# A change to a kernel

A Trainium2 kernel in raw Bass. Each change is traced through the code before it is run; then its result is given, and at the end why.

## The inputs

From the reference program:

~~~python
D_MODEL = 1024
BATCH = 1
SEQ = 256
DEPTH = 2
N_HEADS = 16
HEAD_DIM = D_MODEL // N_HEADS
D_FF = ((8 * D_MODEL // 3 + 127) // 128) * 128
CONV_WIDTH = 3
CHUNK = 64
Q_BLOCK = 128
N_A_LAYERS = DEPTH // 2
N_B_LAYERS = DEPTH - N_A_LAYERS
RMS_EPS = 1e-6
FORGET_BIAS = 3.0
N_MIXERS = 2
N_ATTN_LAYERS = (DEPTH + 1) // 2
N_REC_LAYERS = DEPTH // 2
HEAD_DIM_2 = 64
N_HEADS_2 = D_MODEL // HEAD_DIM_2
N_KV_HEADS = 2
GROUP = N_HEADS_2 // N_KV_HEADS
ATTN_WIDTH = N_HEADS_2 * HEAD_DIM_2
KV_WIDTH = N_KV_HEADS * HEAD_DIM_2
ATTN_IN = 2 * ATTN_WIDTH + 2 * KV_WIDTH
WINDOW = 128
ATTN_BLOCK = 128
ROPE_THETA = 500000.0
ROPE_DIM = HEAD_DIM_2 // 4
REC_HEADS = 8
REC_KEY_DIM = 128
REC_VALUE_DIM = D_MODEL // REC_HEADS
FORGET_DIM = REC_HEADS * REC_KEY_DIM
REC_WIDTH = REC_HEADS * REC_VALUE_DIM
REC_IN = 2 * FORGET_DIM + 2 * REC_WIDTH
REC_CHUNK = 32
NORM_EPS = 1e-6
_drawn_inputs = setup_inputs
def setup_inputs(seed=0):
    out = dict(first_inputs(seed))
    for name, value in second_inputs(seed + 1).items():
        if name != "x":
            out[name + "_2"] = value
    return out
def setup_inputs(seed=0):
    import zlib
    import numpy as np
    out = dict(_drawn_inputs(seed))
    spreads = {}
    factors = {'pre_norm_w_2': 3.141,
     'post_norm_w_2': 4.831,
     'attn_sinks_2': 5.254,
     'rec_lb_logits_2': 2.802,
     'rec_gnorm_w_2': 27.207,
     'attn_b_out_2': 8.0}
    for name, (base, spread) in spreads.items():
        noise = np.random.default_rng([zlib.crc32(name.encode()), seed]).standard_normal(out[name].shape)
        drawn = base * np.exp(spread * noise) if base else spread * noise
        out[name] = __import__('jax').numpy.asarray(drawn.astype(out[name].dtype))
    for name, factor in factors.items():
        out[name] = (out[name] * factor).astype(out[name].dtype)
    return out
~~~

## The kernel

This version passes the check below. Parts that the changes do not touch are left out, as marked.

~~~python
from contextlib import ExitStack
import numpy as np
import concourse.bass as bass
from concourse import mybir
F32 = mybir.dt.float32
F32R = mybir.dt.float32r
BF16 = mybir.dt.bfloat16
I32 = mybir.dt.int32
I8 = mybir.dt.int8
ALU = mybir.AluOpType
ACT = mybir.ActivationFunctionType
AX = mybir.AxisListType
P = 128
D = 1024
T = 256
TT = T // P
KT = D // P
H = 16
DH = D // H
FF = 2816
NJ = FF // 256
KVW = 128
REC_H = 8
EPS = 1e-6
QSCALE = DH ** -0.5
# ... lines 26 to 32 left out
PLAN = [("sb_qk0", "F", 4), ("sb_v0", "wide", 1), ("sb_qk1", "F", 4), ("sb_v1", "wide", 1), ("sb_o", "o", 2), ("ffn0", "ffn", NJ),
        ("fox_q", "T", 2), ("fox_k0", "F", 2), ("fox_v0", "wide", 1), ("fox_k1", "F", 2), ("fox_v1", "wide", 1), ("fox_o", "o", 2), ("ffn1", "ffn", NJ),
# ... lines 35 to 39 left out
U0, E0 = {}, {}
V_FREED, S_FREED = [], []
_u = _v = _s = 0
for _name, _kind, _n in PLAN:
    U0[_name], E0[_name] = _u, len(V_FREED)
    _u += UNITS_OF[_kind] * _n
    if _kind != "o":
        for _c in range(_n):
# ... lines 48 to 51 left out
            S_FREED.append(_s)
# ... lines 53 to 60 left out
def build(nc, stream, pvec, post_g, x_in, wf, bf, b_in, b_out, sinks, gnorm, pos, out):
    with ExitStack() as ctx:
        def sb(name, shape, dt=F32):
            return ctx.enter_context(nc.sbuf_tensor(name, shape, dt))
        def sem(name):
            return ctx.enter_context(nc.semaphore(name))
# ... lines 67 to 77 left out
        vt = sb("vt", [P, TT, D])
# ... lines 79 to 110 left out
        psC = ctx.enter_context(nc.psum_tensor("psC", [P, 4, 512], F32))
        psD = ctx.enter_context(nc.psum_tensor("psD", [P, 4, 512], F32))
        psD_rows = psD[:, :, :].rearrange("p (t b) n -> p t (b n)", t=TT)
# ... lines 114 to 125 left out
        lo_done = sem("lo_done")
        unit_done = sem("unit_done")
        chunk_freed_v = sem("chunk_freed_v")
        chunk_freed_s = sem("chunk_freed_s")
# ... lines 130 to 165 left out
        sz = {n: sem(f"stick_{n}") for n in ("logit", "ln", "kept", "cleared", "split", "later", "exp", "prob", "out", "ohi", "olo")}
        sm = [{n: sem(f"{s}_{n}") for n in ("logit", "max", "exp", "norm", "turned", "pT", "out", "gated", "ohi", "olo")}
# ... lines 168 to 171 left out
        gate = {n: sem(f"gate_{n}") for n in ("z", "tanh", "made")}
        ffn = [{n: sem(f"ffn{i}_{n}") for n in ("upper", "lower", "added", "scaled", "centre", "tap1", "gate", "up", "gelu", "g", "g_hi", "g_lo")} for i in range(2)]
        rec = {n: sem(f"rec_{n}") for n in ("bound", "bounds", "sigmoid", "silu", "cleared", "ready", "decayed", "total", "level", "cross", "crossed",
                                            "picked", "copied", "gate", "o", "osq", "sums", "omean", "oscale", "scaled", "gated", "turned", "ohi", "olo")}
        stored = sem("stored")
        block = ctx.enter_context(nc.Block())
        def region(at, n):
            return arena[:, at:at + n]
# ... lines 180 to 186 stand in the diff
        def up_bank(e, a):
            return (2 * (e % 2) + 2 + a) % 4
        st_khi, st_klo = ([heads2(o[:, :, :].rearrange("p k t -> p (k t)")[:, 5 * T:8 * T])] * 6
                          + [heads2(x[:, 768 * i:768 * i + 768]) for i in range(2)] for o, x in zip((oT_hi, oT_lo), flat))
        wf_sb = region(4608, KT * H).rearrange("p (k n) -> p k n", k=KT)
        wf_hi, wf_lo = (wf_r[:, i, :].rearrange("p (k n) -> p k n", k=KT) for i in range(2))
        ftmp = arena[0:H, 9984:10752].rearrange("p (i t) -> p i t", t=T)
        f_bias = region(3840, 384 * H).rearrange("p (h n) -> p h n", h=H)
        f_rows = nc.dram_tensor("f_rows", (H, T), F32, kind="Internal").ap()
        cv = region(0, 2048).rearrange("p (b g a t) -> p b g a t", b=2, g=2, a=2)
        ge = region(2048, 1024).rearrange("p (b n) -> p b n", b=2)
        gf = region(3072, 512)
        xs = region(3584, 1024).rearrange("p (g a t) -> p g a t", g=2, a=2)
        x_low = region(9344, 1024).rearrange("p (g a t) -> p g a t", g=2, a=2)
        qk_tok = region(2304, 2304).rearrange("p (t w) -> p t w", t=TT)
        kdup = region(4608, 512).rearrange("p (t g r d) -> p t g r d", t=TT, g=2, r=2)
        rtmp = region(5120, 1152).rearrange("p (i n d) -> p i n d", i=4, d=ROPE_HALF)
        bin_bc = region(6272, 1280)
# ... lines 205 to 207 left out
        gate_th = region(10112, 512).rearrange("p (a t) -> p a t", a=2)
        gated_t = region(10624, 512).rearrange("p (b n) -> p b n", b=2)
        half_bz = region(11136, KT)
        neg_sink = region(11144, H)
        keep_f = region(0, 2048)
        kk = region(2048, 2048)
        X = [region(4096, 2048), region(6144, 2048)]
        sc_diag = region(8192, 2048)
        sc_cross = region(10240, 1024)
# ... lines 217 to 223 left out
        cross_banks = psD[:, 2:4, :]
# ... lines 225 to 228 left out
        def window_out(p):
            return psD[:, 2 * (p % 2):2 * (p % 2) + 2, 384:512]
        def group_out(w, g):
            return psD[:, 0, :] if g == 3 else psC[:, ((3, 1, 2), (1, 3, 2))[w][g], :]
# ... lines 233 to 260 left out
        def o_bank(i, tt, c):
            if i in (0, 2, 4):
                return psC[:, 2 * tt + 1 - c, :]
            return psD[:, 2 * tt + c, :]
        def xpart(n, b):
            if n % 2:
                return psD[:, b, :]
            return psC[:, 2 * ((E_FIRST[n] + 1) % 2) + b, :] if b < 2 else psD[:, b - 2, :]
# ... lines 269 to 272 left out
        def kv_tile(k, tt):
            return (xpart(4, tt) if k < 4 else psD[:, tt, :])[:, P * (k % 4):P * (k % 4) + P]
# ... lines 275 to 277 left out
        def spread_bank(n):
            return psD[:, 0 if n % 2 else 3, 0:T]
# ... lines 280 to 320 left out
        def _(pool):
# ... lines 322 to 326 left out
            def keep(view, op, fill, base, pattern, mult):
                return nc.gpsimd.affine_select(out=view, in_=view, compare_op=op, fill=fill, base=base,
                                               pattern=pattern, channel_multiplier=mult)
# ... lines 330 to 333 left out
            keep(ident_b[:, :], ALU.not_equal, 1.0, 0, [[-1, P]], 1).then_inc(first_consts, 1)
            keep(neg_tri[:, :], ALU.is_ge, 0.0, 0, [[-1, P]], 1).then_inc(first_consts, 1)
# ... lines 336 to 347 left out
            keep(mask_level[:, 0, :], ALU.not_equal, 1.0, 0, [[-1, P]], 1).then_inc(consts_pool, 1)
            for a in (0, 256):
                keep(mask_window[:, a:a + P], ALU.is_ge, NEG, 0, [[-1, P]], 1).then_inc(consts_pool, 1)
            keep(mask_window[:, P:2 * P], ALU.is_gt, NEG, 0, [[1, P]], -1).then_inc(consts_pool, 1)
            def clear_sums(p):
                pool.wait_ge(sz["kept"], p + 1)
                for a in (0, 2 * P):
                    ins = keep(st_soft[p % 2][:, :, a:a + P], ALU.is_gt, 0.0, 0, [[0, 2], [1, P]], -1)
                ins.then_inc(sz["cleared"], 1)
# ... lines 357 to 363 stand in the diff
                clear_sums(2 * g + 1)
                clear_probs(2 * g)
                clear_probs(2 * g + 1)
            clear_group(0)
            for li, m in enumerate(LEVELS):
                half = level_view(mask_level[:, li + 1, :], m)[:, :, 1, :]
                keep(half, ALU.is_ge, 0.0, 0, [[-2 * m, P // (2 * m)], [0, m]], 1).then_inc(pool_step, 1)
                done += 1
            pool.wait_ge(pool_step, done)
            clear_group(1)
            for li, m in enumerate(LEVELS):
                half = level_view(mask_level[:, li + 1, :], m)[:, :, 1, :]
                keep(half, ALU.is_ge, 0.0, m - 1, [[2 * m, P // (2 * m)], [0, m]], -1).then_inc(consts_pool, 1)
# ... lines 377 to 394 left out
            def forget_bias():
# ... lines 396 to 401 left out
                for g in range(4):
# ... lines 403 to 406 left out
                    keep(f_bias[:, heads_, 2 * P:384], ALU.is_ge, NEG, 0, [[0, 4], [-1, P]], 1).then_inc(forget["masked"], 1)
# ... lines 408 to 429 left out
        def _(act):
# ... lines 431 to 531 left out
            def evac(name, c, dst, n):
                chunk_wait(name, c)
                act.wait_ge(row_scale, TT * n + 2)
                nc.scalar.activation(dst, bank(E0[name] + c, 1), ACT.Copy, scale=st[:, 2 * n, 4, 1:2]).then_inc(chunk_freed_s, 1)
            def rec_values(c):
                chunk_wait("rec_i", c)
                act.wait_ge(row_scale, TT * 5 + 2)
                for tt in range(TT):
                    ins = nc.scalar.activation(vt[:, tt, 512 * c:512 * c + 512], bank(E0["rec_i"] + c, tt), ACT.Copy,
                                               scale=st[:, 10, 4, tt:tt + 1])
                ins.then_inc(chunk_freed_s, 1)
            def conv_ffn(layer):
# ... lines 544 to 592 left out
                with act.Fori(0, (NJ - 5) // 2) as i:
                    for par in range(2):
                        j = 2 * i + (3 + par)
                        def split(k):
                            first = u0 + 3 * (3 + par) + k
                            split_hi(first + 6 * i, first % HL, first % RAW, i * (6 // RAW) + whole_loads(first), False)
# ... lines 599 to 608 left out
            def stick():
                s = sz
                u0 = U0["sb_qk0"]
                def soft(p):
                    act.wait_ge(s["logit"], p + 1)
                    if p >= 2:
                        act.wait_ge(s["split"], p - 1)
                    part = st_soft[p % 2]
                    settle(nc.scalar.activation(part, psD[:, 2 * (p % 2):2 * (p % 2) + 2, 0:384], ACT.Abs))
                    settle(nc.scalar.activation(part, part, ACT.Exp, scale=-1.0))
# ... lines 619 to 627 stand in the diff
                def values_evac(i):
                    e = E0[f"sb_v{i}"]
                    act.wait_ge(unit_done, u0 + 6 * i + 6)
                    act.wait_ge(row_scale, TT)
                    for tt in range(TT):
                        ins = nc.scalar.activation(vt[:, tt, 512 * i:512 * i + 512], bank(e, tt), ACT.Copy, scale=st[:, 0, 4, tt:tt + 1])
# ... lines 634 to 646 stand in the diff
                        split_to(u0 + 3 * g + 7)
                    probs(2 * g + 1)
                    split_to(u0 + 3 * g + 8)
                out_hi(3)
            def pair_exps(w, p):
                s = sm[w]
                act.wait_ge(s["max"], p + 1)
                for r in range(2):
                    i = 2 * p + r
                    for q, (a, b) in enumerate(((0, P), (P, 384))):
                        part = pair_p[p % 3][:, r, a:b]
                        ins = nc.scalar.activation(part, part, ACT.Exp, bias=nmx[:, w, i, q:q + 1], accum_out=sums[:, w, i, q:q + 1])
                if w:
                    pair = esink[:, 2 * p:2 * p + 2, :]
                    ins = nc.scalar.activation(pair, pair, ACT.Exp)
                ins.then_inc(s["exp"], 1)
            def probs_turned(w, p):
# ... lines 664 to 667 left out
                nc.scalar.activation(pair_pT[w][p % 2], psD[:, 2 * (p % 2):2 * (p % 2) + 2, 0:384], ACT.Copy).then_inc(s["pT"], 1)
            def fox():
                s = sm[0]
                u0 = U0["fox_k0"]
                def out_hi(g):
                    act.wait_ge(s["out"], g + 1)
                    nc.scalar.activation(oT_hi[:, 2 * g:2 * g + 2, :].rearrange("p k t -> p (k t)"), group_out(1, g), ACT.Copy).then_inc(s["ohi"], 1)
                def values_evac(i):
# ... lines 676 to 678 left out
                    for tt in range(TT):
                        ins = nc.scalar.activation(vt[:, tt, 512 * i:512 * i + 512], bank(e, tt), ACT.Copy, scale=st[:, 4, 4, tt:tt + 1])
                    ins.then_inc(chunk_freed_s, 1)
                for g in range(4):
                    if g == 2:
                        out_hi(1)
# ... lines 685 to 688 left out
                    if g % 2:
                        out_hi(g - 1)
# ... lines 691 to 694 left out
                out_hi(3)
            def window():
# ... lines 697 to 709 left out
                def out_hi(p):
                    act.wait_ge(s["gated"], p + 1)
                    nc.scalar.activation(oT_hi[:, p, :], gated_t[:, p % 2, :], ACT.Copy).then_inc(s["ohi"], 1)
# ... lines 713 to 728 left out
                out_hi(0)
                out_hi(1)
# ... lines 731 to 736 left out
                out_hi(2)
                out_hi(3)
# ... lines 739 to 745 left out
                out_hi(4)
                out_hi(5)
# ... lines 748 to 752 left out
                out_hi(6)
                out_hi(7)
# ... lines 755 to 791 left out
            settle(nc.scalar.activation(ftmp[:, 1, :], ftmp[:, 1, :], ACT.Exp, scale=-1.0))
# ... lines 793 to 833 left out
            def gate_silu(c):
                act.wait_ge(chunk_freed_v, V_FREED[E0["rec_z"] + c])
                act.wait_ge(chunk_freed_s, S_FREED[E0["rec_z"] + c])
# ... lines 837 to 847 left out
            def copy_blocks(n):
# ... lines 849 to 851 left out
                if m < 64:
                    for at in range(0, P, 2 * m):
                        local = at % 64 // 2
                        src = psD[at:at + m, level_bank(n), :].rearrange("p (g t) -> p g t", t=32)[:, :, local:local + m]
                        ins = nc.scalar.activation(tiles[at:at + m, :, at + m:at + 2 * m], src, ACT.Copy)
                else:
                    for h in range(2):
                        src = psD[64 * h:64 * h + 64, 0, :].rearrange("p (g t) -> p g t", t=m)
# ... lines 860 to 872 left out
            def out_squares(tt):
                act.wait_ge(rec["o"], tt + 1)
                for b in range(2):
                    at = tt * D + 512 * b
                    nc.scalar.activation(X[0][:, at:at + 512], psD[:, 2 * tt + b, :], ACT.Square).then_inc(rec["osq"], 1)
            def out_hi(b):
                for tt in range(TT):
                    act.wait_ge(rec["turned"], 2 * b + tt + 1)
                    nc.scalar.activation(oT_hi[:, 4 * b:4 * b + 4, tt * P:tt * P + P], blocks4(turned_bank(tt, b)),
                                         ACT.Copy).then_inc(rec["ohi"], 1)
# ... lines 883 to 887 left out
            out_hi(0)
# ... lines 889 to 891 left out
            out_hi(1)
# ... lines 893 to 895 left out
        def _(dve):
# ... lines 897 to 998 left out
            def post(i):
# ... lines 1000 to 1024 left out
                if i < 5:
                    dve.wait_ge(norm_gain, 2 * TT * i + 3)
                    dve.wait_ge(norm_scale, TT * i + 2)
                    first = 256 if i % 2 else P
                    for cols, signal in ((slice(0, first), first_rows), (slice(first, 512), h_new)):
# ... lines 1030 to 1048 left out
            def evac_features(name, c, dst, scale=None, signal=None, first=0):
                chunk_wait(name, c)
                for b in range(2):
                    k = 4 * (c - first) + 2 * b
# ... lines 1053 to 1063 left out
            def conv_ffn(layer):
                f, u0, e0 = ffn[layer], U0[f"ffn{layer}"], E0[f"ffn{layer}"]
                def scaled(j, up_done, first=False):
                    for g in range(2):
                        if first:
# ... lines 1069 to 1117 left out
                with dve.Fori(0, (NJ - 5) // 2) as i:
                    for par in range(2):
                        j = 2 * i + (3 + par)
                        def split(k):
                            first = u0 + 3 * (3 + par) + k
                            split_lo(first + 6 * i, first % HL, first % RAW)
# ... lines 1124 to 1133 left out
            def stick():
# ... lines 1135 to 1140 left out
                def keys(g):
                    dve.wait_ge(unit_done, u0 + stick_unit(g, 1) + 1)
                    V.tensor_tensor(kT[:, 2 * g:2 * g + 2, :], along(bank(e0 + stick_chunk(g, 1), 0)), row_bc, ALU.mult).then_inc(chunk_freed_v, 1)
                def keep(p):
                    dve.wait_ge(s["ln"], p + 1)
                    part = st_soft[p % 2]
                    V.scalar_tensor_tensor(part, psD[:, 2 * (p % 2):2 * (p % 2) + 2, 0:384], 0.0, part, ALU.max, ALU.add).then_inc(s["kept"], 1)
# ... lines 1148 to 1156 left out
                def out_lo(g):
                    dve.wait_ge(s["ohi"], g + 1)
                    hi, lo = (o[:, 2 * g:2 * g + 2, :].rearrange("p k t -> p (k t)") for o in (oT_hi, oT_lo))
                    V.tensor_tensor(lo, group_out(0, g), hi.bitcast(F32), ALU.subtract).then_inc(s["olo"], 1)
                queries(0)
                split_to(u0 + 3)
                keys(0)
                split_to(u0 + 4)
                for g in range(4):
# ... lines 1166 to 1171 stand in the diff
                    cut(2 * g)
                    if g % 2 == 0:
                        queries(g + 1)
# ... lines 1175 to 1182 stand in the diff
                    if g == 1:
                        queries(2)
                    split_to(u0 + 3 * g + 7)
                    if g == 1:
                        rope_angles()
                out_lo(3)
            def pair_max(w, p):
                s = sm[w]
# ... lines 1191 to 1196 left out
                for r in range(2):
                    i = 2 * p + r
                    for q, (a, b) in enumerate(((0, P), (P, 384))):
                        ins = V.tensor_tensor_reduce(pair_p[p % 3][:, r, a:b], psD[:, at + r, a:b],
# ... lines 1201 to 1209 left out
            def normalize(w, p):
                s = sm[w]
                pair = slice(2 * p, 2 * p + 2)
                dve.wait_ge(s["exp"], p + 1)
# ... lines 1214 to 1229 left out
            def fox():
                s = sm[0]
                u0 = U0["fox_k0"]
                def out_lo(g):
                    dve.wait_ge(s["ohi"], g + 1)
                    hi, lo = (o[:, 2 * g:2 * g + 2, :].rearrange("p k t -> p (k t)") for o in (oT_hi, oT_lo))
                    V.tensor_tensor(lo, group_out(1, g), hi.bitcast(F32), ALU.subtract).then_inc(s["olo"], 1)
                for g in range(4):
# ... lines 1238 to 1242 left out
                    if g:
                        out_lo(g - 1)
# ... lines 1245 to 1248 left out
                out_lo(3)
            heads = qk_tok.rearrange("p t (h d) -> p t h d", d=DH)
            def rope_rows(first, n, at):
                hd = heads[:, :, first:first + n, :]
# ... lines 1253 to 1261 left out
            def keys_and_values():
                e = E0["at_kv"]
                dve.wait_ge(unit_done, U0["at_kv"] + 1)
                for tt in range(TT):
                    kv, r = bank(e, tt), st[:, 8, 4, tt:tt + 1]
                    V.scalar_tensor_tensor(qk_tok[:, tt, D:D + KVW], kv[:, 0:KVW], r, bin_bc[:, D:D + KVW], ALU.mult, ALU.add)
                    ins = V.scalar_tensor_tensor(vt[:, tt, 0:KVW], kv[:, KVW:2 * KVW], r, bin_bc[:, D + KVW:D + 2 * KVW],
# ... lines 1269 to 1273 left out
                keys = qk_tok[:, :, D:D + KVW].rearrange("p t (g d) -> p t g d", g=2)
                V.tensor_copy(kdup[:, :, :, 0, :], keys)
                V.tensor_copy(kdup[:, :, :, 1, :], keys).then_inc(rope["applied"], 1)
# ... lines 1277 to 1285 left out
            def copy_turned():
                dve.wait_ge(rope["turned"], 1)
                for b in range(2):
                    V.tensor_scalar(qT[:, 2 * b:2 * b + 2, :].rearrange("p k t -> p (k t)"), psD[:, b, :], QSCALE, None, ALU.mult)
                V.tensor_copy(kT[:, 0:2, :].rearrange("p k t -> p (k t)"), psD[:, 2, :]).then_inc(rope["copied"], 1)
            def window():
# ... lines 1292 to 1307 left out
                def out_lo(p):
                    dve.wait_ge(s["ohi"], p + 1)
                    V.tensor_tensor(oT_lo[:, p, :], gated_t[:, p % 2, :], oT_hi[:, p, :].bitcast(F32), ALU.subtract).then_inc(s["olo"], 1)
# ... lines 1311 to 1328 left out
                out_lo(0)
                out_lo(1)
# ... lines 1331 to 1341 left out
                out_lo(2)
                out_lo(3)
# ... lines 1344 to 1351 left out
                out_lo(4)
                out_lo(5)
# ... lines 1354 to 1358 left out
                out_lo(6)
                out_lo(7)
# ... lines 1361 to 1422 left out
            settle(V.tensor_tensor(ftmp[:, 0, :], psD[0:H, 2, 0:T], scale_row[0:H, :], ALU.mult))
# ... lines 1424 to 1507 left out
            def pick_diagonal():
# ... lines 1509 to 1511 left out
                got = psD[:, 0:2, :].rearrange("p k n -> p (k n)").rearrange("p (g t) -> p g t", t=64)
# ... lines 1513 to 1515 left out
            def pick(n):
# ... lines 1517 to 1520 left out
                got = psD[:, level_bank(n), :].rearrange("p (g b m) -> p g b m", b=nb, m=m)
# ... lines 1522 to 1573 left out
            def out_scaled(tt):
                dve.wait_ge(rec["oscale"], tt + 1)
                for b in range(2):
                    at = tt * REC_H + 4 * b
                    V.tensor_tensor(blocks4(X[1][:, tt * D + 512 * b:tt * D + 512 * b + 512]), blocks4(psD[:, 2 * tt + b, :]),
# ... lines 1579 to 1585 left out
            def out_lo(b):
                for tt in range(TT):
                    dve.wait_ge(rec["ohi"], 2 * b + tt + 1)
                    V.tensor_tensor(oT_lo[:, 4 * b:4 * b + 4, tt * P:tt * P + P], blocks4(turned_bank(tt, b)),
                                    oT_hi[:, 4 * b:4 * b + 4, tt * P:tt * P + P].bitcast(F32), ALU.subtract).then_inc(rec["olo"], 1)
# ... lines 1591 to 1599 left out
            out_lo(0)
# ... lines 1601 to 1605 left out
            out_lo(1)
# ... lines 1607 to 1609 left out
        def _(pe):
            MM = nc.tensor.matmul
            def product3(out, lhs, rhs, start, stop):
                MM(out, lhs[0], rhs[0], start=start, stop=False, skip_group_check=True)
                MM(out, lhs[0], rhs[1], start=False, stop=False, skip_group_check=True)
                return MM(out, lhs[1], rhs[0], start=False, stop=stop, skip_group_check=True)
            def stay_warm(out, count, constant):
                for _ in range(count):
                    MM(out, constant[:, :], constant[:, :], start=True, stop=True, skip_group_check=True)
# ... lines 1619 to 1630 left out
            def turn(n):
                if n == 0:
                    pe.wait_ge(ident_made, 1)
                    stay_warm(psD[:, 3, 0:P], 7, ident)
                    for tt in range(TT):
                        transposes(0, tt, range(KT))
                    stay_warm(psD[:, 3, 0:P], 2, ident)
# ... lines 1638 to 1657 left out
            def wait_banks(e):
                if e >= 2:
                    pe.wait_ge(chunk_freed_v, V_FREED[e - 2])
                    pe.wait_ge(chunk_freed_s, S_FREED[e - 2])
# ... lines 1662 to 1673 left out
            def up_wide(u, uslot, half, e, half_done, banks_free):
# ... lines 1675 to 1677 left out
                for pair in ((0, 1), (2, 3)):
                    if half == 0 and banks_free[pair[0] // 2] is not None:
                        pe.wait_ge(*banks_free[pair[0] // 2])
                    for k in range(4):
                        kk_ = 4 * half + k
                        for a in pair:
                            MM(psC[:, up_bank(e, a), :], hi[:, k, a * P:a * P + P], xT[:, kk_, :, :].rearrange("p i t -> p (i t)"),
                               start=(kk_ == 0), stop=False, skip_group_check=True)
                        for a in pair:
                            ins = MM(psC[:, up_bank(e, a), 0:T], lo[:, k, a * P:a * P + P], xT[:, kk_, 0, :], start=False,
                                     stop=(kk_ == KT - 1), skip_group_check=True)
# ... lines 1689 to 1691 left out
            def features_first(u0, e, xt, n):
                for half in range(2):
# ... lines 1694 to 1701 left out
                    for b in range(2 * half, 2 * half + 2):
# ... lines 1703 to 1705 left out
                        for kk_ in (2 * b, 2 * b + 1):
                            x_k_wait(n, kk_)
                            k = kk_ % 4
                            for a in range(4):
                                MM(out(a), hi[:, k, a * P:a * P + P], xt[0][:, kk_, :], start=(kk_ == 0 and a % 2 == 0), stop=False,
                                   skip_group_check=True)
                                MM(out(a), lo[:, k, a * P:a * P + P], xt[0][:, kk_, :], start=False, stop=False, skip_group_check=True)
# ... lines 1713 to 1715 left out
                        for kk_ in (2 * b, 2 * b + 1):
                            k = kk_ % 4
                            for a in range(4):
                                ins = MM(out(a), hi[:, k, a * P:a * P + P], xt[1][:, kk_, :], start=False, stop=(kk_ == KT - 1),
                                         skip_group_check=True)
# ... lines 1721 to 1748 left out
            def narrow_first(u, e, xt, n):
                hi, lo = (a(u).rearrange("p (k n) -> p k n", k=KT) for a in (unit_hi, unit_lo))
                def rounded(tt, ks):
                    out, rows = bank(e, tt)[:, 0:256], slice(tt * P, tt * P + P)
                    for k in ks:
# ... lines 1754 to 1757 left out
                        MM(out, xt[0][:, k, rows], hi[:, k, :], start=(k == 0), stop=False, skip_group_check=True)
                        MM(out, xt[0][:, k, rows], lo[:, k, :], start=False, stop=False, skip_group_check=True)
                def remainders(tt, ks):
                    out, rows = bank(e, tt)[:, 0:256], slice(tt * P, tt * P + P)
                    for k in ks:
# ... lines 1763 to 1766 left out
                        ins = MM(out, xt[1][:, k, rows], hi[:, k, :], start=False, stop=(k == KT - 1), skip_group_check=True)
# ... lines 1768 to 1780 left out
            def tokens_rounded_first(u, outs, half, xt):
                hi, lo = (a(u).rearrange("p (k n) -> p k n", k=4) for a in (unit_hi, unit_lo))
                pe.wait_ge(hi_done, u + 1)
                for tt in range(TT):
                    rows = slice(tt * P, tt * P + P)
                    for k in range(4):
                        for x in xt:
                            MM(outs[tt], x[:, 4 * half + k, rows], hi[:, k, :], start=(half == k == 0 and x is xt[0]), stop=False,
                               skip_group_check=True)
                pe.wait_ge(lo_done, u + 1)
                for tt in range(TT):
                    rows = slice(tt * P, tt * P + P)
                    for k in range(4):
                        ins = MM(outs[tt], xt[0][:, 4 * half + k, rows], lo[:, k, :], start=False, stop=(half == 1 and k == 3),
                                 skip_group_check=True)
# ... lines 1796 to 1802 left out
            def quartered(u, e, xt):
# ... lines 1804 to 1815 left out
                for b in range(4):
# ... lines 1817 to 1819 left out
                    for k in (2 * b, 2 * b + 1):
                        if u == 0:
                            x_k_wait(0, k)
                        for a, out in enumerate(outs_):
                            MM(out, hi[:, k, a * P:a * P + P], xt[0][:, k, :], start=(k == 0 and a == 0), stop=False, skip_group_check=True)
                    if u == 0:
                        x_lo_wait(0, b)
                    for k in (2 * b, 2 * b + 1):
                        for a, out in enumerate(outs_):
                            MM(out, hi[:, k, a * P:a * P + P], xt[1][:, k, :], start=False, stop=False, skip_group_check=True)
                    weights_lo(b)
                    for k in (2 * b, 2 * b + 1):
                        for a, out in enumerate(outs_):
                            ins = MM(out, lo[:, k, a * P:a * P + P], xt[0][:, k, :], start=False, stop=(k == KT - 1), skip_group_check=True)
                ins.then_inc(unit_done, 1)
            def conv_ffn(layer):
# ... lines 1836 to 1838 left out
                def down_part(d, u, uslot, par, tt, c, first=False, last=False):
# ... lines 1840 to 1843 left out
                    for k in range(2):
                        ins = product3(psD[:, 2 * tt + c, :],
                                       (gT_hi[:, par, k, tt * P:tt * P + P], gT_lo[:, par, k, tt * P:tt * P + P]),
                                       (hi[:, k, 512 * c:512 * c + 512], lo[:, k, 512 * c:512 * c + 512]),
                                       start=(first and k == 0), stop=(last and k == 1))
                    return ins
                def down(d, u, uslot, par, first):
                    for tt in range(TT):
                        for c in range(2):
                            ins = down_part(d, u, uslot, par, tt, c, first)
# ... lines 1854 to 1870 left out
                with pe.Fori(0, (NJ - 5) // 2) as i:
                    for par in range(2):
                        j0 = 3 + par
                        first = u0 + 3 * j0 - 1
                        for half in range(2):
                            up_wide(first + half + 6 * i, (first + half) % HL, half, e0, f["upper"], banks_free(2 * i + j0))
                        down(2 * i + (j0 - 1), first + 2 + 6 * i, (first + 2) % HL, (j0 - 1) % 2, False)
# ... lines 1878 to 1919 left out
            def out_piece(i, u0, c, tt, tiles, first):
# ... lines 1921 to 1927 left out
                for k in tiles:
                    ins = product3(o_bank(i, tt, c), (oT_hi[:, k, rows], oT_lo[:, k, rows]), (hi[:, k % 4, :], lo[:, k % 4, :]),
                                   start=(first and k == 0), stop=(k == KT - 1))
# ... lines 1931 to 1939 left out
            def turn_probs(w, p):
                s = sm[w]
                pe.wait_ge(s["norm"], p + 1)
                for r in range(2):
                    for b in range(3):
                        cols = slice(P * b, P * b + P)
                        ins = nc.tensor.transpose(psD[:, 2 * (p % 2) + r, cols], pair_p[p % 3][:, r, cols], ident[:, :])
                ins.then_inc(s["turned"], 1)
            def pair_logits(zs, p, keys, opens=False):
                for a, b, q in ((0, P, slice(0, P)), (P, 384, slice(P, T))):
                    for r, z in enumerate(zs):
                        rows = slice(DH * r, DH * r + DH)
                        ins = MM(z[:, a:b], qT[rows, p, q], kT[rows, keys, 0:b - a], start=(opens and a == 0), stop=(a > 0),
                                 skip_group_check=True)
                return ins
            def stick():
                s = sz
                e0, u0, uo = E0["sb_qk0"], U0["sb_qk0"], U0["sb_o"]
                def logit_banks(p):
                    return [psD[:, 2 * (p % 2) + r, :] for r in range(2)]
                def logits(g):
                    pe.wait_ge(chunk_freed_v, V_FREED[e0 + stick_chunk(g, 1)])
                    for p in (2 * g, 2 * g + 1):
                        if g:
                            pe.wait_ge(s["exp"], p - 1)
                        zs = logit_banks(p)
                        for r, z in enumerate(zs):
                            rows = slice(DH * r, DH * r + DH)
                            MM(z[:, 0:T], kT[rows, p, 0:P], qT[rows, p, :], start=True, stop=False, skip_group_check=True)
                        for r, z in enumerate(zs):
                            rows = slice(DH * r, DH * r + DH)
                            ins = MM(z[:, T:384], kT[rows, p, P:T], qT[rows, p, P:T], start=False, stop=False, skip_group_check=True)
                        ins.then_inc(s["logit"], 1)
                def later(p):
                    pe.wait_ge(s["split"], p + 1)
                    for r in range(2):
                        z = psD[:, 2 * (p % 2) + r, :]
                        for part in (st_khi[p], st_klo[p]):
                            MM(z[:, 0:384], neg_tri_r[:, :], part[:, r, :], start=False, stop=False, skip_group_check=True)
                            ins = MM(z[:, P:T], neg_ones_r[:, :], part[:, r, T:384], start=False, stop=(part is st_klo[p]), skip_group_check=True)
                    ins.then_inc(s["later"], 1)
                def outs_group(g):
                    pe.wait_ge(s["prob"], 2 * g + 2)
                    pe.wait_ge(chunk_freed_s, S_FREED[E0[f"sb_v{g // 2}"]])
                    for i in range(2):
                        p, cols = 2 * g + i, group_out(0, g)[:, i * T:i * T + T]
# ... lines 1986 to 1994 stand in the diff
                    pe.wait_ge(s["olo"], p)
                def piece(c, tt, tiles):
                    return out_piece(0, uo, c, tt, tiles, True)
                def stream_piece(at):
                    i, at = at // 24, at % 24
                    if at < 16:
                        features_piece(E0[f"sb_qk{i}"] + at // 4, U0[f"sb_qk{i}"] + at // 4, at % 4)
                    else:
                        values_piece(E0[f"sb_v{i}"], U0[f"sb_v{i}"], at - 16)
                LATER = {15: 0, 19: 1, 27: 2, 31: 3, 39: 4, 43: 5}
                quartered(u0, e0, (xT_hi, xT_lo))
                quartered(u0 + 1, e0 + 1, (xT_hi, xT_lo))
                pe.wait_ge(first_consts, 2)
                pe.wait_ge(consts_act, 2)
                for at in range(8, 48):
# ... lines 2010 to 2019 stand in the diff
                        later(LATER[at])
                    stream_piece(at)
                out_ready(2)
                piece(0, 0, (0, 1))
                piece(0, 0, (2, 3))
                outs_group(2)
                piece(0, 1, (0, 1))
                piece(0, 1, (2, 3)).then_inc(unit_done, 1)
# ... lines 2028 to 2034 left out
                outs_group(3)
# ... lines 2036 to 2041 left out
            def forget_product():
                pe.wait_ge(consts_dve, 2)
                out = psD[0:H, 2, 0:T]
                for b in range(4):
                    pe.wait_ge(kv_hi_done, b + 1)
                    for k in (2 * b, 2 * b + 1):
                        MM(out, wf_hi[:, k, :], xT_hi[:, k, :], start=(k == 0), stop=False, skip_group_check=True)
                        MM(out, wf_lo[:, k, :], xT_hi[:, k, :], start=False, stop=False, skip_group_check=True)
                    pe.wait_ge(kv_lo_done, b + 1)
                    for k in (2 * b, 2 * b + 1):
                        ins = MM(out, wf_hi[:, k, :], xT_lo[:, k, :], start=False, stop=(k == KT - 1), skip_group_check=True)
                ins.then_inc(forget["product"], 1)
            def fox():
# ... lines 2055 to 2057 left out
                def keys(g, parts):
                    for part in parts:
                        features_piece(e0 + fox_chunk(g), u0 + fox_unit(g), part)
# ... lines 2061 to 2065 left out
                def logit_banks(p):
                    return [psD[:, 2 * (p % 2) + r, :] for r in range(2)]
# ... lines 2068 to 2073 left out
                def outs_group(g):
                    pe.wait_ge(s["pT"], 2 * g + 2)
                    pe.wait_ge(chunk_freed_s, S_FREED[E0[f"fox_v{g // 2}"]])
                    for i in range(2):
                        p, cols = 2 * g + i, group_out(1, g)[:, i * T:i * T + T]
                        o = [cols[DH * r:DH * r + DH] for r in range(2)]
                        first = [(2 * p + r) * DH for r in range(2)]
                        for r in range(2):
                            MM(o[r], vt[:, 0, first[r]:first[r] + DH], pair_pT[0][i][:, r, 0:T], start=(i == 0), stop=False, skip_group_check=True)
                        for r in range(2):
                            ins = MM(o[r][:, P:T], vt[:, 1, first[r]:first[r] + DH], pair_pT[0][i][:, r, T:384], start=False, stop=True,
                                     skip_group_check=True)
                    ins.then_inc(s["out"], 1)
                def piece(c, tt, tiles):
                    return out_piece(2, uo, c, tt, tiles, True)
                pe.wait_ge(kv_lo_done, 4)
                keys(0, range(4))
                keys(1, range(2))
                logits(0)
                keys(1, range(2, 4))
                vals(0, range(4))
                turn_probs(0, 0)
                turn_probs(0, 1)
# ... lines 2097 to 2105 stand in the diff
                outs_group(1)
                logits(2)
                keys(3, range(2, 4))
                out_ready(1)
                vals(1, range(4))
                turn_probs(0, 4)
                turn_probs(0, 5)
                vals(1, range(4, 6))
                logits(3)
                vals(1, range(6, 8))
# ... lines 2116 to 2130 stand in the diff
                    piece(c, 0, (4, 5))
                out_ready(4)
                for c in range(2):
                    piece(c, 0, (6,))
                last_pieces(piece, [(4, 5), (6, 7)])
            def window():
                s = sm[1]
                uz, uo = U0["at_z"], U0["at_o"]
                def gate_piece(i, part):
                    features_piece(E0["at_z"] + i, uz + i, part)
                def bias_rows(c):
                    pe.wait_ge(bias_split, 2)
                    for tt in range(TT):
                        MM(o_bank(4, tt, c), two_rows, bout[:, 512 * c:512 * c + 512], start=True, stop=False, skip_group_check=True)
                def piece(c, tt, tiles):
                    return out_piece(4, uo, c, tt, tiles, False)
                def logits(g):
# ... lines 2148 to 2151 left out
                    for p in (2 * g, 2 * g + 1):
                        zs = [psD[:, 2 * (p % 2) + r, :] for r in range(2)]
                        pair_logits(zs, p, p // 4, True).then_inc(s["logit"], 1)
                def outs_group(g):
                    pe.wait_ge(s["pT"], 2 * g + 2)
                    for p in (2 * g, 2 * g + 1):
                        home, probs, key = window_out(p), pair_pT[1][p % 2], slice((p // 4) * DH, (p // 4) * DH + DH)
                        for r in range(2):
                            MM(home[DH * r:DH * r + DH, 0, :], vt[:, 0, key], probs[:, r, 0:P], start=True, stop=True, skip_group_check=True)
                        for r in range(2):
                            MM(home[DH * r:DH * r + DH, 1, :], vt[:, 0, key], probs[:, r, P:T], start=True, stop=False, skip_group_check=True)
                        for r in range(2):
                            ins = MM(home[DH * r:DH * r + DH, 1, :], vt[:, 1, key], probs[:, r, T:384], start=False, stop=True,
                                     skip_group_check=True)
                        ins.then_inc(s["out"], 1)
# ... lines 2167 to 2185 left out
                outs_group(0)
# ... lines 2187 to 2193 left out
                outs_group(1)
# ... lines 2195 to 2205 left out
                outs_group(2)
# ... lines 2207 to 2219 left out
                outs_group(3)
# ... lines 2221 to 2252 left out
            for k in range(4):
                for tt in range(TT):
                    at = (k % 2) * T + tt * P
                    nc.tensor.transpose(psD[:, k // 2, at:at + P], qk_tok[:, tt, k * P:k * P + P], ident[:, :])
            for g in range(2):
                for tt in range(TT):
                    at = g * T + tt * P
                    ins = nc.tensor.transpose(psD[:, 2, at:at + P], kdup[:, tt, g, :, :].rearrange("p r d -> p (r d)"), ident[:, :])
# ... lines 2261 to 2267 left out
            def level_diagonal():
                pe.wait_ge(rec["ready"], 2)
                pe.wait_ge(rec["silu"], 2)
                for i in range(TT * REC_H):
                    at = 64 * (i % 8)
                    for h in range(2):
                        ins = MM(psD[64 * h:64 * h + 64, i // 8, at:at + 64], kk_tiles[i][:, 64 * h:64 * h + 64],
                                 qT[:, i // 2, P * (i % 2) + 64 * h:P * (i % 2) + 64 * h + 64], start=(i % 8 == 0), stop=True,
                                 skip_group_check=True)
                ins.then_inc(rec["level"], 1)
            def level(n):
# ... lines 2279 to 2283 left out
                for i in range(TT * REC_H):
                    for h in range(2):
                        late = query_tiles[i][:, 64 * h:64 * h + 64].rearrange("p (b two m) -> p b two m", two=2, m=m)[:, :, 1, :]
                        out = psD[64 * h:64 * h + used, level_bank(n), 32 * i:32 * i + 32].rearrange("p (b m) -> p b m", m=m)
                        ins = MM(out, kk_tiles[i][:, 64 * h:64 * h + used], late, start=(i == 0), stop=True, skip_group_check=True)
                ins.then_inc(rec["level"], 1)
            def level_last():
                pe.wait_ge(rec["decayed"], 8)
                pe.wait_ge(rec["picked"], 5)
                for i in range(8):
                    for h in range(2):
                        ins = MM(psD[64 * h:64 * h + 64, 0, 64 * i:64 * i + 64], kk_tiles[8 * h + i][:, 0:64], query_tiles[8 * h + i][:, 64:P],
                                 start=(i == 0), stop=True, skip_group_check=True)
                ins.then_inc(rec["level"], 1)
            def cross():
                pe.wait_ge(rec["copied"], 2)
                pe.wait_ge(rec["decayed"], 9)
                for g in range(REC_H):
                    ins = MM(cross_banks[:, g // 4, P * (g % 4):P * (g % 4) + P], kk_tiles[2 * g], query_tiles[2 * g + 1],
                             start=(g % 4 == 0), stop=True, skip_group_check=True)
                ins.then_inc(rec["cross"], 1)
            def outputs(tt):
                pe.wait_ge(chunk_freed_v, V_FREED[E0["rec_i"] + 1])
                pe.wait_ge(chunk_freed_s, S_FREED[E0["rec_i"] + 1])
                pe.wait_ge(rec["copied"], 3)
                pe.wait_ge(rec["crossed"], 1)
                for g in range(REC_H):
                    o = psD[:, 2 * tt + g // 4, P * (g % 4):P * (g % 4) + P]
                    s_tile = 2 * g + tt
                    ins = MM(o, sc_diag[:, P * s_tile:P * s_tile + P], vt[:, tt, P * g:P * g + P], start=(g % 4 == 0),
                             stop=(tt == 0), skip_group_check=True)
                    if tt:
                        ins = MM(o, sc_cross[:, P * g:P * g + P], vt[:, 0, P * g:P * g + P], start=False, stop=True,
                                 skip_group_check=True)
                ins.then_inc(rec["o"], 1)
            def turn_outputs(b):
                pe.wait_ge(chunk_freed_v, V_FREED[E0["rec_z"] + b])
                pe.wait_ge(chunk_freed_s, S_FREED[E0["rec_z"] + b])
# ... lines 2322 to 2426 left out
~~~

## The check

Each version is built for the chip and then run in the instruction-level simulator with its race detector on. The run must end, and the outputs must be finite and agree with the reference within bounds. A version can fail by a data race, a semaphore race, a deadlock, NaN or inf, wrong values, a read of memory that it has not written, or a refusal by the build. The simulator fills memory that was never written with NaN and refuses most reads of bytes that still belong to an earlier tile.

## Change 1, to the kernel above

~~~diff
--- before.py
+++ after.py
@@ -180,7 +180,7 @@
         def heads2(ap):
             return ap.rearrange("p (h n) -> p h n", h=2)
         st_soft = [heads2(region(768 * i, 768)) for i in range(2)]
-        st_prob = [heads2(region(1536 + 768 * i, 768)) for i in range(2)]
+        st_prob = [heads2(region(1536 + 768 * i, 768)) for i in range(4)]
         pair_p = [region(768 * i, 768).rearrange("p (h n) -> p h n", h=2) for i in range(3)]
         pair_pT = [[region(at + 768 * i, 768).rearrange("p (h n) -> p h n", h=2) for i in range(2)] for at in (2304, 8576)]
         flat = [xT[:, 4 * i:4 * i + 4].rearrange("p k i t -> p (k i t)") for i in range(2)]
@@ -357,7 +357,7 @@
             def clear_probs(p):
                 pool.wait_ge(sz["exp"], p + 1)
                 for a in (0, 2 * P):
-                    ins = keep(st_prob[p % 2][:, :, a:a + P], ALU.is_gt, 0.0, 0, [[0, 2], [1, P]], -1)
+                    ins = keep(st_prob[p % 4][:, :, a:a + P], ALU.is_gt, 0.0, 0, [[0, 2], [1, P]], -1)
                 ins.then_inc(sz["prob"], 1)
             def clear_group(g):
                 clear_sums(2 * g)
@@ -619,9 +619,9 @@
                     nc.scalar.activation(part, part, ACT.Ln, bias=1.0).then_inc(s["ln"], 1)
                 def probs(p):
                     act.wait_ge(s["later"], p + 1)
-                    if p >= 2:
-                        act.wait_ge(s["out"], p // 2)
-                    nc.scalar.activation(st_prob[p % 2], psD[:, 2 * (p % 2):2 * (p % 2) + 2, 0:384], ACT.Exp).then_inc(s["exp"], 1)
+                    if p >= 4:
+                        act.wait_ge(s["out"], p // 2 - 1)
+                    nc.scalar.activation(st_prob[p % 4], psD[:, 2 * (p % 2):2 * (p % 2) + 2, 0:384], ACT.Exp).then_inc(s["exp"], 1)
                 def out_hi(g):
                     act.wait_ge(s["out"], g + 1)
                     nc.scalar.activation(oT_hi[:, 2 * g:2 * g + 2, :].rearrange("p k t -> p (k t)"), group_out(0, g), ACT.Copy).then_inc(s["ohi"], 1)
@@ -634,13 +634,14 @@
                     ins.then_inc(chunk_freed_s, 1)
                 for g in range(4):
                     if g == 2:
+                        out_hi(0)
                         out_hi(1)
                     soft(2 * g)
                     if g % 2:
                         values_evac(g // 2)
                     soft(2 * g + 1)
-                    if g % 2:
-                        out_hi(g - 1)
+                    if g == 3:
+                        out_hi(2)
                     split_to(u0 + 3 * g + 6)
                     probs(2 * g)
                     if g < 3:
@@ -1166,6 +1167,7 @@
                     if g > 1:
                         keys(g)
                     if g == 2:
+                        out_lo(0)
                         out_lo(1)
                     split_to(u0 + 3 * g + 5)
                     keep(2 * g)
@@ -1175,8 +1177,8 @@
                     if g < 3:
                         split_to(u0 + 3 * g + 6)
                     keep(2 * g + 1)
-                    if g % 2:
-                        out_lo(g - 1)
+                    if g == 3:
+                        out_lo(2)
                     cut(2 * g + 1)
                     if g == 0:
                         keys(1)
@@ -1986,9 +1988,9 @@
                         o = [cols[DH * r:DH * r + DH] for r in range(2)]
                         first = [(2 * p + r) * DH for r in range(2)]
                         for r in range(2):
-                            MM(o[r], vt[:, 0, first[r]:first[r] + DH], st_prob[i][:, r, 0:T], start=(i == 0), stop=False, skip_group_check=True)
+                            MM(o[r], vt[:, 0, first[r]:first[r] + DH], st_prob[p % 4][:, r, 0:T], start=(i == 0), stop=False, skip_group_check=True)
                         for r in range(2):
-                            ins = MM(o[r][:, P:T], vt[:, 1, first[r]:first[r] + DH], st_prob[i][:, r, T:384], start=False, stop=True,
+                            ins = MM(o[r][:, P:T], vt[:, 1, first[r]:first[r] + DH], st_prob[p % 4][:, r, T:384], start=False, stop=True,
                                      skip_group_check=True)
                     ins.then_inc(s["out"], 1)
                 def out_ready(p):
@@ -2010,10 +2012,9 @@
                     if at % 12 == 10:
                         g = at // 12
                         if g == 2:
+                            outs_group(0)
                             outs_group(1)
                         logits(g)
-                    if at == 26:
-                        outs_group(0)
                     if at == 40:
                         out_ready(1)
                     if at in LATER:
@@ -2097,9 +2098,8 @@
                 vals(0, range(4, 6))
                 logits(1)
                 vals(0, range(6, 8))
-                keys(2, range(2))
+                keys(2, range(4))
                 outs_group(0)
-                keys(2, range(2, 4))
                 turn_probs(0, 2)
                 turn_probs(0, 3)
                 keys(3, range(2))
@@ -2116,15 +2116,16 @@
                 out_ready(2)
                 piece(0, 1, (0, 1))
                 piece(0, 1, (2, 3))
-                outs_group(2)
+                pe.wait_ge(chunk_freed_s, S_FREED[E0["fox_v1"]])
                 piece(0, 0, (0, 1))
                 piece(0, 0, (2, 3)).then_inc(unit_done, 1)
+                outs_group(2)
                 turn_probs(0, 6)
                 turn_probs(0, 7)
                 piece(1, 0, (0, 1))
+                piece(1, 0, (2, 3))
                 out_ready(3)
                 piece(1, 1, (0, 1))
-                piece(1, 0, (2, 3))
                 piece(1, 1, (2, 3)).then_inc(unit_done, 1)
                 outs_group(3)
                 for c in range(2):
~~~

### Trace

1. Hunks in order.
 - `st_prob` grows from two to four tiles, arena columns 1536..4608 instead of 1536..3072.
 - Pool `clear_probs` indexes `p % 4`.
 - ACT `probs` indexes `p % 4`; its `out` wait is `p >= 4`, value `p // 2 - 1`.
 - ACT moves `out_hi(0)` from g=1 to g=2; `out_hi(2)` keeps its place at g=3.
 - DVE does the same with `out_lo(0)` and `out_lo(2)`.
 - PE `outs_group` reads `st_prob[p % 4]`.
 - In the PE stick loop `outs_group(0)` moves from at=26 to at=34.
 - In PE fox, all four parts of `keys(2)` precede `outs_group(0)`.
 - `outs_group(2)` moves behind `piece(0, 0, ...)`, an explicit `chunk_freed_s` wait takes its old place, and `piece(1, 0, (2, 3))` moves before `out_ready(3)`.

2. Slot reuse. p=0..3 fill slots 0..3 with no wait. p=4 and 5 refill slots 0 and 1, last read by `outs_group(0)`; the wait is out >= 4//2-1 = 1. p=6 and 7 refill slots 2 and 3, read by `outs_group(1)`; the wait is out >= 2. Pool's clear of slot p%4 waits exp >= p+1, and PE waits prob >= 2g+2. For g=2, i=0, p=4, so PE reads slot 0, which ACT and Pool wrote for p=4. Every reader, clearer and writer agrees on the index. The ACT write covers all 384 columns of both heads, so no unwritten byte reaches PE.

3. Do the new columns 3072..4608 meet another tenant? `gf` is 3072..3584, `xs` 3584..4608, `f_bias` 3840..9984, `pair_pT[0]` 2304..3840, and `wf_sb` begins at 4608, exactly where slot 3 ends. `gf` and `xs` hold ffn0 intermediates, and ffn0 consumes the stick output, whose projection needs olo of the last group and hence the last `st_prob` read. `f_bias` overlaps `xs` and serves fox after ffn0, so its values must be laid down after ffn0's use of `xs`. `qk_tok`, `kk` and `X` belong to later layers. `rope_angles()` runs on DVE at stick g=1, when slots 2 and 3 are live; its scratch is in left-out lines, as are some other views. No printed tenant conflicts.

4. Does dropping `outs_group(0)` at 26 lose an ordering? The block carried waits on prob >= 2 and on the freeing of sb_v0. psD reuse at at=22 and at=34 is guarded by `pe.wait_ge(s["exp"], p - 1)`: for p=4 that is exp >= 3, so `probs(2)` has read the banks. psC reuse by the stream is guarded by chunk counts such as those in `wait_banks`. At 34 `outs_group(0)` still waits prob >= 2 and the v0 freeing before it reads `vt`. Nothing depended on the earlier position.

5. Is the output bank of group 0 still free, and read out before reuse? `group_out(0, 0)` is psC bank 3 and `group_out(0, 1)` is psC bank 1, so the two back-to-back groups use different banks and `start=(i == 0)` clears only its own. If chunks alternate bank pairs, as the indices suggest, sb_v1 (chunk 9) takes banks 2 and 3, and its pieces are at=40..47. At 40 `out_ready(1)` contains `pe.wait_ge(s["olo"], p)`, that is olo >= 1, so `out_lo(0)` is done, and it follows ohi >= 1. Bank 3 is therefore read out before reuse.

6. Deadlock in stick?
 - PE at 34 needs prob >= 4, so `probs(2)` and `probs(3)`, at ACT g=1. They need later 3 and 4, issued at 27 and 31, before 34. They no longer need any out, so ACT finishes g=1 alone.
 - ACT g=2 then waits out >= 1 and out >= 2, both from PE at 34.
 - Does PE before 34 need anything ACT does after `out_hi(0)`? Piece 33 is unit u0+6+2 = u0+8. ACT has called split_to(u0+11) by the end of g=1, and DVE split_to(u0+10).
 - DVE at g=2 does `keys(2)` first, needing a sb_qk1 chunk streamed before 34, then waits ohi 1 and 2. `queries(2)` was done at g=1. The old code already waited for `out_lo(1)` here, so `out_lo(0)` in front adds only a dependence on PE's same stop.
 - `logits(2)` on PE follows both groups and waits on keys that DVE handled before `out_lo(0)`. No cycle.

7. Do the counters keep their meaning? ohi is raised in order 0, 1 (g=2), 2 (g=3), 3 (end); olo likewise. `out_hi(2)` at g=3 stands where `out_hi(g - 1)` stood. It writes oT tiles 4 and 5, and tile 5 overlaps `st_khi[0..5]` (5T..8T). It waits out >= 3, and `outs_group(2)` follows `later(5)` at 43 on PE, whose matmuls complete in program order. Groups 0 and 1 touch tiles 0..3 only, clear of the split area.

8. fox, `keys(2, range(4))` before `outs_group(0)`. Group 0 goes to psC bank 1, while a feature chunk sits in a `bank(e, 0)`, which is even. Could parts 2 and 3 wait for a split that ACT or DVE performs only after `out_hi(0)` or `out_lo(0)`? ACT reaches `out_hi(0)` at g=1 and DVE `out_lo(0)` at g=1. The unit is the first of fox_k1, whose parts 0 and 1 were already required before `outs_group(0)`. The waits inside `features_piece` and the split calls around the fox loops are left out. A remainder wait in part 2 alone could close a cycle only if DVE split that unit after `out_lo(0)`. Stick's schedule runs splits several units ahead, so the printed lines do not show one.

9. fox, `outs_group(2)` later. `o_bank(2, tt, c)` is psC[2tt+1-c]: piece(0,0) bank 1, piece(0,1) bank 3, piece(1,0) bank 0, piece(1,1) bank 2.
 - Bank 1 can hold fox_v1's second half; the removed group carried the wait for its freeing. The added `pe.wait_ge(chunk_freed_s, S_FREED[E0["fox_v1"]])` stands before piece(0,0) and also covers piece(1,0) in bank 0.
 - Group 2 is in psC bank 2. Only piece(1,1) writes there, still after `out_ready(3)`, that is olo >= 3.
 - piece(1,0,(2,3)) reads tiles 2 and 3, covered by `out_ready(2)`, and writes bank 0. Moving it earlier is harmless.

10. Deadlock and unit counts there. `piece(0, 0, (2, 3)).then_inc(unit_done, 1)` is still after piece(0,1), so the first weight unit's last reader signals; piece(1,1,(2,3)) remains last for the second. piece(0,0) uses the unit piece(0,1) has just used, so out >= 3 is only delayed. `turn_probs(0, 6)` still follows `outs_group(2)`, and piece(1,0,(0,1)) already preceded `out_ready(3)`.

11. Weighing. The riskiest new access is ACT's write of `st_prob[2]` and `st_prob[3]` in columns 3072..4608 during stick. Printed tenants there belong to later layers, and slot reuse closes with `act.wait_ge(s["out"], p // 2 - 1)`. The bank-1 wait lost in fox is restored by the added line. What remains is unseen: scratch of `rope_angles`, and the split order around `keys(2)`. No printed line leads to a failure, so the forecast is a pass.

Verdict before the run: it passes the check (chance of passing: 83 in 100).

### Result

The version passed the check.

## Why change 1 passed

A near version failed with a data race:

~~~text
PsumBankConflict: PSUM bank conflict (core 0): Activation READ(psC) and the earlier PE WRITE(psC) both use PSUM bank 1, partitions 0-31, and nothing orders them: the earlier instruction is PE instruction #2391 and engine Activation is only synchronized with PE instructions through #2372.
Prior Instruction I-6032 :  PE Matmult wait:S[lo_done]>=62 out=[dt.float32@psC_set+512:[[2048, 128], [1, 512]]] in=[dt.float32r@w_hi_set+3072:[[6144, 128], [1, 512]], dt.float32r@oT_hi_set+512:[[2048, 128], [1, 128]]] start_tensor_calc=False stop_tensor_calc=False tile_size=(128, 128) tile_position=(0, 0) 
[cut]
~~~

From that version to this one:

~~~diff
--- before.py
+++ after.py
@@ -2117,4 +2117,5 @@
                 piece(0, 1, (0, 1))
                 piece(0, 1, (2, 3))
+                pe.wait_ge(chunk_freed_s, S_FREED[E0["fox_v1"]])
                 piece(0, 0, (0, 1))
                 piece(0, 0, (2, 3)).then_inc(unit_done, 1)
~~~

The weak spot is the fox output projection. `o_bank(2, 0, 0)` is `psC[:, 2 * tt + 1 - c, :]`, so `piece(0, 0, ...)` writes psC bank 1. ACT's `values_evac(1)` reads the fox_v1 product out of `bank(e, tt)`, likely with its second half in bank 1.

Before the change, `outs_group(2)` stood ahead of that piece, and its `pe.wait_ge(chunk_freed_s, S_FREED[E0["fox_v1"]])` (2 // 2 = 1) held PE until ACT had finished. Moving the group behind the piece takes this wait along. The added line puts it back.

The near version differs by that line alone. Its message names an Activation read and a PE write in bank 1 that nothing orders. The PE operand is `oT_hi_set+512`, which is tile 2 at tt 0, written to `psC_set+512`: the first product of `piece(0, 0, (2, 3))`. That ACT's read is `values_evac(1)` is likely, since the message is cut.

The deciding rule is the message's, that two engines' accesses to one bank and quadrant must be ordered. The Trainium skill's PSUM page agrees: two engines on one bank and quadrant collide, reads included.

In stick, the enlarged `st_prob` stays ordered by `act.wait_ge(s["out"], p // 2 - 1)`.

The trace in hindsight. The forecast was right. Step 9 decided it: it saw that the moved group "carried the wait for its freeing" and that the added line covers bank 1, which is what the near run shows. Recounted: slot 3 ends at 1536 + 4 * 768 = 4608; p = 6 waits out >= 2; the four pieces use banks 1, 3, 0 and 2. Step 5 guessed the bank alternation, step 8 that a feature chunk sits in an even bank, and steps 3 and 8 left `rope_angles` scratch and the split order open. The pass settles those doubts for the simulator's schedule; the chip was not run.

To carry over. When a block of matmuls is moved later on its queue, list the waits inside it and check whether an instruction it used to precede, here a write to another PSUM bank, relied on one of them.
